# A change to a kernel

A Trainium2 kernel in Tile. Each change is traced through the code before it is run; then its result is given, and at the end why.

## The inputs

From the reference program:

~~~python
D_MODEL = 1024
BATCH = 1
SEQ = 512
DEPTH = 2
GRID_W = 64
CTX_LEN = 256
HEAD_DIM = 128
ROPE_THETA = 10000.0
EPS = 1e-6
NEG_INF = -1e30
RET_HEADS = 4
RET_DK = HEAD_DIM
RET_DV = HEAD_DIM
RET_WIDTH = RET_HEADS * RET_DV
RET_CHUNK = 128
ATT_Q_HEADS = 4
ATT_KV_HEADS = 2
ATT_GROUP = ATT_Q_HEADS // ATT_KV_HEADS
ATT_WIDTH = ATT_Q_HEADS * HEAD_DIM
ATT_KV_WIDTH = ATT_KV_HEADS * HEAD_DIM
WINDOW = 128
ATT_BLOCK = 128
EVEN_SPLITS = (RET_WIDTH, 2 * RET_WIDTH, 3 * RET_WIDTH, 4 * RET_WIDTH, 4 * RET_WIDTH + ATT_WIDTH, 4 * RET_WIDTH + ATT_WIDTH + ATT_KV_WIDTH)
EVEN_IN = 4 * RET_WIDTH + ATT_WIDTH + 2 * ATT_KV_WIDTH
EVEN_OUT = RET_WIDTH + ATT_WIDTH
HG_DK = 128
HG_HEADS = D_MODEL // HG_DK
HG_DV = D_MODEL // HG_HEADS
HG_FWIDTH = HG_HEADS * HG_DK
HG_VWIDTH = HG_HEADS * HG_DV
HG_CHUNK = 16
ODD_SPLITS = (HG_FWIDTH, 2 * HG_FWIDTH, 3 * HG_FWIDTH, 3 * HG_FWIDTH + HG_VWIDTH)
ODD_IN = 3 * HG_FWIDTH + 2 * HG_VWIDTH
MOE_GROUPS = 4
MOE_TOP_K = 2
~~~

The reference program's inputs, by name, type and shape:

~~~text
x: float32 [1, 512, 1024]
c: float32 [1, 1024]
ctx: float32 [1, 256, 1024]
c_ctx: float32 [1024]
ada_w: float32 [2, 1024, 6144]
ada_b: float32 [2, 6144]
norm_w: float32 [2, 2, 1024]
final_norm_w: float32 [1024]
ev_w_in: float32 [1, 1024, 3072]
ev_w_out: float32 [1, 1024, 1024]
ret_decay_raw: float32 [1, 2, 4]
att_sink: float32 [1, 4]
od_w_in: float32 [1, 1024, 5120]
od_w_out: float32 [1, 1024, 1024]
hg_lb_logits: float32 [2, 1024]
hg_norm_w: float32 [1, 128]
moe_wg: float32 [2, 1024, 4]
moe_bg: float32 [2, 4]
moe_we: float32 [2, 4, 1024, 8]
moe_be: float32 [2, 4, 8]
moe_w1: float32 [2, 32, 1024, 512]
moe_w3: float32 [2, 32, 1024, 512]
moe_w2: float32 [2, 32, 512, 1024]
~~~

## The kernel

This version passes the check below. Parts that the changes do not touch are left out, as marked.

~~~python
import math
from contextlib import ExitStack
import numpy as np
import concourse.bass as bass
import concourse.tile as tile
from concourse import mybir
F32 = mybir.dt.float32
F16 = mybir.dt.float16
BF = mybir.dt.bfloat16
I32 = mybir.dt.int32
AF = mybir.ActivationFunctionType
ALU = mybir.AluOpType
AX = mybir.AxisListType
PSUM = bass.MemoryType.PSUM
DRAM = bass.MemoryType.DRAM
D = 1024
NCTX = 256
NX = 512
NT = 768
SCALE = 128 ** -0.5
EPS = 1e-6
NE = 32
CAP = 96
NOV = 16
NCOL = NE + NOV
BIG = 1.0e6
WS = 2.0 ** 10
HS = 2.0 ** 5
YS = (2.0 ** 4, 2.0 ** 2)
UN = 1.0 / (WS * HS)
QS = 2.0 ** 4
PS = 2.0 ** 10
CONST_COLS = {}
def const_arrays():
    out = {}
    def put(group, name, a):
        a = np.asarray(a, np.float32)
        parts = out.setdefault(group, [])
        CONST_COLS[name] = (group, sum(p.shape[1] for p in parts), a.shape[1])
        parts.append(a)
    p = np.arange(128)
    rows = lambda a: np.tile(np.asarray(a)[None, :], (128, 1))
# ... lines 43 to 51 left out
    col = np.tile(np.arange(64, dtype=np.float32), 8)
# ... lines 53 to 68 left out
CONSTS = const_arrays()
class Kern:
    def __init__(s, ctx, tc, A):
        s.tc, s.nc, s.A, s.ctx = tc, tc.nc, A, ctx
        s.dbg = {k[4:]: v for k, v in A.items() if k.startswith("dbg_")}
        s.tog = 0
    def dump(s, name, view_out, tile_ap):
        if name in s.dbg:
            s.nc.gpsimd.dma_start(view_out(s.dbg[name]), tile_ap)
    def copy(s, out, in_, scale=None):
        s.tog ^= 1
        if s.tog:
            s.nc.scalar.activation(out, in_, AF.Copy, scale=1.0 if scale is None else scale)
        elif scale is None:
            s.nc.vector.tensor_copy(out, in_)
        else:
            s.nc.vector.tensor_scalar(out, in_, scale, None, op0=ALU.mult)
    def pool(s, name, bufs=1, side=None, psum=False):
        kw = dict(space=PSUM) if psum else {}
        return s.tc.tile_pool(name=name, bufs=bufs, side=side, reuse_waits="tile", **kw)
    def wtile(s, name):
        s.wn += 1
        r = s.rings[s.wn % len(s.rings)]
        return r.tile([128, 2048], F32, tag="w", name=name)
# ... lines 93 to 105 left out
    def wsplit(s, views, shape, pool, name="ws", raw=None, v=None, late=False):
# ... lines 107 to 109 left out
        hi = pool.tile([128, 2048], F16, tag=name + "h", name=name + "h").rearrange("p (a b) -> p a b", a=a)
        lo = pool.tile([128, 2048], F16, tag=name + "l", name=name + "l").rearrange("p (a b) -> p a b", a=a)
# ... lines 112 to 118 left out
    def mm(s, ps, lhsT, rhs, first, last):
        return s.nc.tensor.matmul(ps, lhsT, rhs, start=first, stop=last)
    def pace(s, ins, after, wait=True):
        cl = mybir.DependencyClass.Sync if wait else mybir.DependencyClass.NoSync
        s.tc.add_manual_dep(ins.ins, after.ins.name, mybir.DependencyInfo(cl, mybir.DependencyReason.DATA), reason="pace")
    def mm3(s, ps, L, R, f, first, last):
        fl, fr = f
        s.mm(ps, fl(L[0]), fr(R[0]), first, False)
        s.mm(ps, fl(L[0]), fr(R[1]), False, False)
        return s.mm(ps, fl(L[1]), fr(R[0]), False, last)
    def build(s):
        nc, tc, A, ctx = s.nc, s.tc, s.A, s.ctx
        s.const = ctx.enter_context(s.pool("const"))
        s.rings = [ctx.enter_context(s.pool("ring", bufs=4, side="right"))]
        s.wn = 0
        s.dram = ctx.enter_context(tc.tile_pool(name="dram", bufs=1, space=DRAM))
        s.small = ctx.enter_context(s.pool("small", bufs=3))
        s.xres = s.dram.tile([NT, D], F32, name="xres")
        s.xmid = [s.dram.tile([NT, D], F32, name=f"xmid{i}") for i in range(2)]
        s.h2d = [s.dram.tile([NT, D], F32, name=f"h2d{i}") for i in range(2)]
        s.yd = [s.dram.tile([2 * NT, D], F32, name=f"yd{i}") for i in range(2)]
        s.modd = [[s.dram.tile([8, 512], F32, name=f"modd{l}_{g}") for g in range(3)] for l in range(2)]
# ... lines 141 to 147 left out
    def cload(s, group, pool, q):
        n = CONSTS[group].shape[1]
        t = pool.tile([128, n], F32, name="c" + group)
        q.dma_start(t, s.A[group])
        for k, (g, o, w) in CONST_COLS.items():
            if g == group:
                s.C[k] = t[:, o:o + w]
    def consts(s, ps):
# ... lines 156 to 158 left out
        s.mhalf = s.const.tile([128, 8], F32, name="mhalf")
        nc.gpsimd.memset(s.mhalf, -0.5)
        rows = s.adap.tile([128, 128], F32, name="vrows")
# ... lines 162 to 170 left out
        s.vfm = s.const.tile([128, 128], F32, name="vfm")
        t = ps.tile([128, 512], F32, tag="g", name="vps")
        nc.tensor.transpose(t[:, :128], rows, s.ident)
        nc.vector.tensor_copy(s.vfm, t[:, :128])
        s.cT = s.adap.tile([128, 8, 2, 16], F32, name="cT")
        sc = s.adap.tile([128, 16], F32, name="silc")
# ... lines 177 to 180 left out
    def ada(s, l, g, ps):
        nc, A = s.nc, s.A
        def rows(dst, src, n):
            for j in range(n):
                nc.gpsimd.dma_start(dst[32 * j:32 * j + 32], src[:, j * 512:(j + 1) * 512].to_broadcast([32, 512]))
        ab = s.adap.tile([128, 512], F32, name="adab")
        rows(ab, A["ada_b"][l:l + 1, 2048 * g:2048 * g + 2048], 4)
        if g == 2:
            nb = s.adap.tile([128, 512], F32, name="adan")
            rows(nb, A["norm_w"][l, 1:2], 2)
        pt = ps.tile([128, 512], F32, tag="a", name="adaps")
# ... lines 192 to 197 left out
        m = s.adap.tile([128, 512], F32, name="modr")
        nc.vector.tensor_tensor(m, pt, ab, op=ALU.add)
        if g == 0:
            t = ps.tile([128, 512], F32, tag="a", name="modt")
            for cb in range(4):
                nc.tensor.transpose(t[:, cb * 128:(cb + 1) * 128], m[:, cb * 128:(cb + 1) * 128], s.ident)
            fm = s.const.tile([128, 2, 2, 8], F32, name=f"modfm{l}")
            tv = t.rearrange("p (cb part j r) -> p part j cb r", cb=4, part=2, j=2)
            nw = s.small.tile([128, 8], F32, name="nwh", bufs=1)
# ... lines 207 to 214 left out
        else:
# ... lines 216 to 218 left out
            t = ps.tile([128, 512], F32, tag="a", name="modt")
# ... lines 220 to 222 left out
            s.modr[l][g] = s.const.tile([128, 2 - l, 8], F32, name=f"modr{l}{g}")
# ... lines 224 to 226 left out
    def ada_half(s, hf, ps):
        nc, A = s.nc, s.A
        ab = s.adap.tile([128, 512], F32, tag=("adab", "adan")[hf], name="adah")
# ... lines 230 to 233 left out
        pt = ps.tile([128, 512], F32, tag="a", name="adaps")
# ... lines 235 to 244 left out
        m = s.adap.tile([128, 512], F32, tag="modr", name="modh")
        nc.vector.tensor_tensor(m, pt, ab, op=ALU.add)
        t = ps.tile([128, 512], F32, tag="a", name="modt")
        for cb in range(4):
            s.ada_end = nc.tensor.transpose(t[:, cb * 128:(cb + 1) * 128], m[:, cb * 128:(cb + 1) * 128], s.ident)
        if hf == 0:
            s.modfm[0] = s.const.tile([128, 2, 2, 8], F32, name="modfm0")
            s.nwh = s.small.tile([128, 8], F32, name="nwh", bufs=1)
# ... lines 253 to 255 left out
        u = s.small.tile([128, 2, 4, 2], F32, name="adau", bufs=2)
# ... lines 257 to 263 left out
    def ada_steps(s, ps, groups):
        for l, g in groups:
            yield from s.ada(l, g, ps)
    def mod_bc(s, l, part, st, pool, tag, q=None):
        t = pool.tile([128, D], F32, tag=tag, name=tag, bufs=1)
        g, pp = divmod(part, 2)
        src = s.modd[l][g].rearrange("(j st) n -> st j n", st=2)[st:st + 1, 2 * pp:2 * pp + 2]
        (q or s.nc.gpsimd).dma_start(t.rearrange("p (j n) -> p j n", j=2), src.to_broadcast([128, 2, 512]))
        return t
    def rstd(s, xt, junk, eng=None):
        nc = s.nc
        ss = s.small.tile([128, 1], F32, name="ss", bufs=4)
        nc.scalar.activation(junk, xt, AF.Square, accum_out=ss)
        v = s.small.tile([128, 1], F32, name="vv", bufs=4)
        (eng or nc.vector).tensor_scalar(v, ss, 1.0 / D, EPS, op0=ALU.mult, op1=ALU.add)
        r = s.small.tile([128, 1], F32, name="rr", bufs=4)
        nc.gpsimd.tensor_tensor(r, v, s.mhalf[:, 0:1], op=ALU.pow)
        return r
    def transpose8(s, dst, src, ps, tag):
        for hf in range(2):
            t = ps.tile([128, 512], F32, tag=tag, name="tp")
            for c in range(4):
                k = hf * 4 + c
                s.nc.tensor.transpose(t[:, c * 128:(c + 1) * 128], src[:, k * 128:(k + 1) * 128], s.ident)
            s.copy(dst(hf), t.rearrange("p (c n) -> p c n", c=4))
    def modulate(s, l, xn, hT, ks):
        nc = s.nc
        fm = s.modfm[l]
        for st, c0, c1 in ((0, NCTX, NT), (1, 0, NCTX)):
            for k in ks:
                sc, sh = fm[:, 1, st, k:k + 1], fm[:, 0, st, k:k + 1]
                nc.scalar.activation(hT[0][:, k, c0:c1], xn[:, k, c0:c1], AF.Identity, scale=sc, bias=sh)
                nc.vector.tensor_scalar(xn[:, k, c0:c1], xn[:, k, c0:c1], sc, sh, op0=ALU.mult, op1=ALU.add)
                nc.vector.tensor_tensor(hT[1][:, k, c0:c1], xn[:, k, c0:c1], hT[0][:, k, c0:c1], op=ALU.subtract)
    def halves(s, pool, shape, name, bufs=1):
        return [pool.tile(shape, F16, tag=name + x, name=name + x, bufs=bufs) for x in "hl"]
    def split_to(s, dst, src, scale):
        s.nc.scalar.activation(dst[0], src, AF.Copy, scale=scale)
        s.nc.vector.scalar_tensor_tensor(dst[1], src, scale, dst[0], op0=ALU.mult, op1=ALU.subtract)
    def proj_fm(s, ps, w, c0, hT, t0, t1):
        p = ps.tile([128, 512], F32, tag="g", name="px")[:, :t1 - t0]
        for k in range(8):
            s.mm3(p, w, hT, (lambda a: a[:, k, c0:c0 + 128], lambda a: a[:, k, t0:t1]), k == 0, k == 7)
        return p
    def proj_tm(s, ps, hT, t, ws, n):
        p = ps.tile([128, 512], F32, tag="g", name="pv")[:, :n]
        m = 8 // len(ws)
        for k in range(8):
            s.mm3(p, hT, ws[k // m], (lambda a: a[:, k, t * 128:(t + 1) * 128], lambda a: a[:, k % m]), k == 0, k == 7)
        return p
    def even(s):
        nc, tc, A = s.nc, s.tc, s.A
        with ExitStack() as es:
            pa = es.enter_context(s.pool("ev"))
            mid, es2 = ExitStack(), ExitStack()
            psp = es.enter_context(s.pool("evps", psum=True))
            class PS:
                def tile(_, shape, dt, tag, name):
                    return psp.tile(shape, dt, tag=tag, name=name, bufs={"g": 2, "s": 3, "t": 1, "o": 1, "a": 1}[tag])
# ... lines 323 to 326 left out
            proj = ExitStack()
            pwo = es2.enter_context(s.pool("evwo", side="right"))
            hT = s.halves(proj.enter_context(s.pool("evH", side="right")), [128, 8, NT], "hT")
            pw = mid.enter_context(s.pool("evwt", bufs=2))
            stage = ExitStack()
            st_ = stage.enter_context(s.pool("evstage", bufs=2))
            xnT = st_.tile([128, 8, NT], F32, name="xnT", bufs=1)
# ... lines 334 to 338 left out
            def x_tile(i, t):
                xt = st_.tile([128, D], F32, name="xt", bufs=5)
                nc.sync.dma_start(xt, s.src_rows(0, t))
                r = s.rstd(xt, junk[:, i * D:(i + 1) * D])
                nc.vector.tensor_scalar(xt, xt, r, None, op0=ALU.mult)
                s.transpose8(lambda hf: xnT[:, hf * 4:hf * 4 + 4, t * 128:(t + 1) * 128], xt, ps, "s")
# ... lines 345 to 360 left out
            sink = s.const.tile([128, 2, 4], F32, name="sink")
            nc.sync.dma_start(sink[:, 0], A["att_sink"].to_broadcast([128, 4]))
            lg = s.const.tile([128, 8], F32, name="lg")
# ... lines 364 to 367 left out
            def rope(dst, px):
                rot = wk.tile([128, 512], F32, name="rot")
                for q in range(4):
                    o = q ^ 1
                    nc.scalar.activation(rot[32 * q:32 * q + 32], px[32 * o:32 * o + 32], AF.Copy)
                nc.vector.tensor_tensor(rot, rot, s.C["ropes"], op=ALU.mult)
                t1 = wk.tile([128, 512], F32, name="t1")
                nc.vector.tensor_tensor(t1, px, s.C["ropec"], op=ALU.mult)
                nc.vector.tensor_tensor(t1, t1, rot, op=ALU.add)
                s.split_to(dst, t1, 1.0)
            def roped(w, c0, dst):
                rope([x[:, NCTX:] for x in dst], s.proj_fm(ps, w, c0, hT, NCTX, NT))
                s.split_to([x[:, :NCTX] for x in dst], s.proj_fm(ps, w, c0, hT, 0, NCTX), UN * QS)
# ... lines 381 to 398 left out
            lgx = s.const.tile([128, 3, 4], F32, name="lgx")
# ... lines 400 to 402 left out
            dl = ph.tile([128, 896], F32, name="dl")
# ... lines 404 to 410 left out
            for h in range(4):
# ... lines 412 to 422 left out
                gt = wk.tile([128, 1280], F32, tag="gt", name="gt")
# ... lines 424 to 428 left out
                if h == 3:
                    proj.close()
                    pool = es2.enter_context(s.pool("evwo2", side="right"))
                    wo[0][0] = s.wsplit(None, [4, 512], pool, "wo00", v=s.wo_load(wov, 0, 0))
                    raws = [s.wo_load(wov, a, 1) for a in range(2)]
                    def last():
                        wo[1] = [s.wsplit(None, [4, 512], pool, f"wo{a}1", v=raws[a], late=True) for a in range(2)]
# ... lines 436 to 440 left out
    def attend(s, g, b, aq, ak, av, y, sink, wk, ps):
# ... lines 442 to 444 left out
        mx = s.small.tile([128, 2, 2], F32, name="amx")
        sb = wk.tile([128, 2, 640], F32, tag="A", name="asb")
        pc = ps.tile([128, 512], F32, tag="s", name="spc")
        for hh in range(2):
            qb = lambda a: a[:, hh, b * 128:(b + 1) * 128]
            s.mm3(pc[:, hh * 256:hh * 256 + 256], aq, ak, (qb, lambda a: a[:, g, :NCTX]), True, True)
            if nl:
                sp = ps.tile([128, 512], F32, tag="s", name="sp")
# ... lines 453 to 460 left out
        ng = s.small.tile([128, 2], F32, name="ang")
        sc = SCALE / QS ** 2
        nc.vector.scalar_tensor_tensor(ng, mx[:, :, 1], -sc, sink[:, 1, 2 * g:2 * g + 2], op0=ALU.mult, op1=ALU.min)
        es = s.small.tile([128, 2], F32, name="aes")
        nc.vector.tensor_tensor(es, ng, sink[:, 0, 2 * g:2 * g + 2], op=ALU.add)
        nc.scalar.activation(es, es, AF.Exp)
        sm = s.small.tile([128, 2, 2], F32, name="asm")
        n = nl * 128 + 256
# ... lines 469 to 474 left out
        den = s.small.tile([128, 2], F32, name="aden")
        nc.vector.tensor_tensor(den, sm[:, :, 1], es, op=ALU.add)
        if nl:
            nc.vector.tensor_tensor(den, den, sm[:, :, 0], op=ALU.add)
# ... lines 479 to 482 left out
        pt = wk.tile([128, 2, 5, 256], F16, tag="gt", name="apt")
        pt = [pt[:, 0], pt[:, 1]]
        for i0 in range(0, len(kbs), 2):
            m_ = min(2, len(kbs) - i0)
            tp = ps.tile([128, 512], F32, tag="t", name="atp")
# ... lines 488 to 492 left out
        o = ps.tile([128, 512], F32, tag="o", name="ao")
# ... lines 494 to 497 left out
    def retain(s, h, qk, v, gt, y, lg, lgx, dl, wk, ps, step, last):
        nc = s.nc
        strips = wk.tile([128, 1536], F32, tag="A", name="strips")
# ... lines 501 to 507 left out
        e1 = wk.tile([128, 2, 128], F32, name="e1", bufs=1)
# ... lines 509 to 516 left out
        for ctx_, q0, n, tiles, tag in ((0, NCTX, NX, (0, 1, 2, 3, 4, 5), "o"), (1, 0, NCTX, (0, 1), "t")):
            o = ps.tile([128, 512], F32, tag=tag, name="ro")[:, :n]
            for i, J in enumerate(tiles):
                sp = ps.tile([128, 512], F32, tag="s", name="rs")[:, :n]
# ... lines 521 to 526 left out
                a = wk.tile([128, 512], F32, name="t1")[:, :n]
                nc.vector.scalar_tensor_tensor(a, sp, SCALE / QS, d, op0=ALU.mult, op1=ALU.mult)
                a2 = [x[:, :n] for x in s.halves(wk, [128, 512], "ra", bufs=3)]
                s.split_to(a2, a, 1.0)
                s.mm3(o, v, a2, (lambda x: x[:, J, h * 128:(h + 1) * 128], lambda x: x), i == 0, i == len(tiles) - 1)
                if i % 2:
                    step()
            sq = wk.tile([128, 512], F32, name="t1")[:, :n]
            nc.scalar.activation(sq, o, AF.Square, scale=QS ** -2)
            ms = ps.tile([128, 512], F32, tag="s", name="rms")[:, :n]
# ... lines 537 to 543 left out
        for q0, n, o, sq in parts:
            nc.scalar.activation(sq, sq, AF.Exp, scale=-0.5)
            t = wk.tile([128, 512], F32, name="rot")[:, :n]
# ... lines 547 to 549 left out
    def src_rows(s, l, t):
        A = s.A
        if l == 0:
            return A["ctx"][0, t * 128:(t + 1) * 128] if t < 2 else A["x"][0, (t - 2) * 128:(t - 1) * 128]
        return s.xres[t * 128:(t + 1) * 128]
    def wo_load(s, w_out, a, b):
        wv = w_out.rearrange("(k p) n -> p k n", p=128)
        return s.wload(wv[:, a * 4:a * 4 + 4, b * 512:(b + 1) * 512], [4, 512])
    def route_prep(s, l, streams, ps, tag):
# ... lines 559 to 565 left out
        for st in streams:
            V.tensor_tensor(q, wge, s.modr[l][1][:, st][:, :, None].to_broadcast([128, 8, 36]), op=ALU.mult)
            V.tensor_reduce(red, q.rearrange("p k n -> p n k"), axis=AX.X, op=ALU.add)
            lb = ps.tile([128, 512], F32, tag=tag, name="lb")[:, :36]
            s.mm(lb, s.C["ones"], red, True, True)
            s.bgm[st] = s.const.tile([128, 36], F32, tag="bgm", name="bgm", bufs=2)
            V.scalar_tensor_tensor(s.bgm[st], lb, 128.0, bge, op0=ALU.mult, op1=ALU.add)
    def mix_out(s, l, y, yc0, wo, tiles, ks, ps, tags):
        nc, tc, A = s.nc, s.tc, s.A
        T = len(tiles)
        un = 1.0 / (WS * YS[l])
        with ExitStack() as es:
            R = s.route_state(l, T)
            with ExitStack() as es2:
# ... lines 580 to 582 left out
                wge = bp.tile([128, 8, 36], F32, name="wge")
# ... lines 584 to 586 left out
                for j, (n, b) in enumerate(order):
                    t = tiles[n]
                    i, c0, st = t - (6 - T), t * 128 - yc0, int(t < 2)
                    if b == 0:
                        if n == 0 or st != int(tiles[n - 1] < 2):
                            m2, m4, m3 = [s.mod_bc(l, part, st, bp, f"m{part}") for part in (2, 4, 3)]
                        xrs[n] = wk.tile([128, D], F32, name="oxr")
# ... lines 594 to 597 left out
                    p = ps.tile([128, 512], F32, tag=tags["po"][j % 3], name="po")
# ... lines 599 to 608 left out
                    xT = wk.tile([128, 8, 128], F32, name="oxT", bufs=1)
                    for hf in range(2):
                        tp = ps.tile([128, 512], F32, tag=tags["tp"], name="tp")
# ... lines 612 to 615 left out
                    lp = ps.tile([128, 512], F32, tag=tags["lp"], name="lp")
                    for k in range(8):
                        s.mm(lp[:, :36], xT[:, k], wge[:, k], k == 0, k == 7)
                    r = s.rstd(xr, wk.tile([128, D], BF, tag="r12", name="ojk", bufs=1))
                    h2 = wk.tile([128, D], F32, name="oh2", bufs=1)
                    nc.vector.scalar_tensor_tensor(h2, xr, r, m4, op0=ALU.mult, op1=ALU.mult)
                    hp = wk.tile([128, D], F32, name="ohp", bufs=1)
# ... lines 623 to 627 left out
    def route_state(s, l, T):
        nc = s.nc
        c = lambda shape, nm, dt=F32: s.const.tile(shape, dt, tag=nm, name=f"{nm}{l}")
        R = dict(l=l, T=T, oh=c([128, T, 2, 32], "roh"), pos=c([128, T, 2], "rpos"), gate=c([128, T, 2], "rgate"),
                 cb=c([128, 2 * T + 1, 32], "rcb", BF), tab=[])
        nc.gpsimd.memset(R["cb"][:, T], 0.0)
        if l == 0:
            s.tri = s.const.tile([128, 2, 128], BF, name="tri")
            nc.gpsimd.tensor_tensor(s.tri[:, 0], s.C["ltri"], s.ident, op=ALU.subtract)
            nc.gpsimd.memset(s.tri[:, 1], 1.0)
        s.R = R
        return R
    def route_tile(s, R, m, i, lp, r, bgm, wk, ps):
        nc, V, C = s.nc, s.nc.vector, s.C
        T = R["T"]
        oh, pos, gate, cb = R["oh"][:, i], R["pos"][:, i], R["gate"][:, i], R["cb"]
        n = [0]
        def tl(shape, dt=F32, bufs=2):
            n[0] += 1
            return wk.tile(shape, dt, name=f"r{n[0]}", bufs=bufs)
        L = tl([128, 36])
        V.scalar_tensor_tensor(L, lp[:, :36], r, bgm, op0=ALU.mult, op1=ALU.add)
        G, E = L[:, 0:4], L[:, 4:36]
# ... lines 651 to 670 left out
        pp = ps.tile([128, 512], F32, tag=R["tags"]["lp"], name="pp")[:, :32]
# ... lines 672 to 692 left out
        if m == 0:
            R["ps"] = [ps.tile([128, 512], F32, tag=t, name="tab" + t)[:, :96] for t in R["tags"]["tab"]]
        sl = tl([128, 2, 2, 128], bufs=1)
        for g, nm in enumerate(("p64", "p32")):
            for k in range(2):
                V.tensor_scalar(sl[:, g, k], C[nm], pos[:, k:k + 1], None, op0=ALU.is_equal)
                s.mm(R["ps"][g], sl[:, g, k], rhs[:, k].rearrange("p a b -> p (a b)"), m == 0 and k == 0, m == T - 1 and k == 1)
    def table(s, R, tp, g, n, wk, name):
        nc, V = s.nc, s.nc.vector
        tv = tp.rearrange("p (a b) -> p a b", a=3)
        mul, half = ((2.0, "half"), (4.0, "quart"))[g]
        z = wk.tile([128, 2, n], F32, tag="r8" if name == "m" else "tz" + name, name="tz" + name, bufs=2 if name == "m" else 1)
        V.tensor_scalar(z, tv[:, 0:2], 0.0, BIG, op0=ALU.is_equal, op1=ALU.mult)
        u = wk.tile([128, 2, n], F32, tag="r8" if name == "m" else "tu" + name, name="tu" + name, bufs=2 if name == "m" else 1)
        V.tensor_scalar(u, tv[:, 0:2], mul, s.C[half], op0=ALU.mult, op1=ALU.add)
        ix = s.const.tile([128, 2, n], I32, name=f"ix{name}{g}{R['l']}")
        V.tensor_tensor(ix, u, z, op=ALU.add)
        gt = s.const.tile([128, n], F32, name=f"gt{name}{g}{R['l']}")
        nc.scalar.activation(gt, tv[:, 2], AF.Copy)
        return ix, gt
    def tables(s, R, ps, wk):
        R["tab"] = [s.table(R, R["ps"][g], g, 32, wk, "m") for g in range(2)]
        T = R["T"]
        pp = ps.tile([128, 512], F32, tag=R["tags"]["lp"], name="cnt")[:, :32]
        s.mm(pp, s.tri[:, 1], R["cb"][:, 2 * T], True, True)
        R["tot"] = s.const.tile([128, 32], F32, tag="tot", name=f"tot{R['l']}")
        s.nc.vector.tensor_copy(R["tot"], pp)
        R["fl"] = s.const.tile([128, 32], I32, tag="fl", name=f"fl{R['l']}")
        s.nc.vector.tensor_scalar(R["fl"], R["tot"], 64.0, None, op0=ALU.is_gt)
    def overflow(s, R, mp, bank):
        nc, V, C = s.nc, s.nc.vector, s.C
        T, l = R["T"], R["l"]
        J = 2 * T
        n = [0]
        def tl(shape, dt=F32):
            n[0] += 1
            return mp.tile(shape, dt, name=f"o{n[0]}")
        def tt(o, a, b, op):
            V.tensor_tensor(o, a, b, op=op)
        tot = R["tot"]
        pkf = R["pos"].rearrange("p t k -> p (t k)")
        ohf = R["oh"].rearrange("p t k e -> p (t k) e")
        ge = tl([128, J, 8])
        tt(ge, pkf[:, :, None].to_broadcast([128, J, 8]), C["capm"][:, None, :].to_broadcast([128, J, 8]), ALU.is_ge)
        jj = tl([128, J])
        V.tensor_reduce(jj, ge, axis=AX.X, op=ALU.add)
        slot = tl([128, J])
        V.scalar_tensor_tensor(slot, jj, -float(CAP), pkf, op0=ALU.mult, op1=ALU.add)
        oe = tl([128, 32, 8])
        tt(oe, tot[:, :, None].to_broadcast([128, 32, 8]), C["capm"][:, None, :].to_broadcast([128, 32, 8]), ALU.is_gt)
        ov = tl([128, 3, 32])
        V.tensor_reduce(ov[:, 0], oe, axis=AX.X, op=ALU.add)
        V.tensor_tensor_scan(ov[:, 1], C["all1"][:, :32], ov[:, 0], 0.0, ALU.mult, ALU.add)
        tt(ov[:, 2], ov[:, 1], ov[:, 0], ALU.subtract)
        ob = C["iota48"][:, None, 0:NOV].to_broadcast([128, 32, NOV])
        om = tl([128, 2, 32, NOV])
        tt(om[:, 0], ob, ov[:, 2, :, None].to_broadcast([128, 32, NOV]), ALU.is_ge)
        tt(om[:, 1], ob, ov[:, 1, :, None].to_broadcast([128, 32, NOV]), ALU.is_lt)
        tt(om[:, 0], om[:, 0], om[:, 1], ALU.mult)
        tt(om[:, 0], om[:, 0], C["iota48"][:, 0:32, None].to_broadcast([128, 32, NOV]), ALU.mult)
        oef = tl([128, NOV])
        V.tensor_reduce(oef, om[:, 0].rearrange("p e b -> p b e"), axis=AX.X, op=ALU.add)
        oi = s.const.tile([128, NOV + 1], I32, name=f"oi{l}")
        V.tensor_copy(oi[:, 0:NOV], oef)
        V.tensor_copy(oi[:, NOV:NOV + 1], ov[:, 1, 31:32])
        tmp = tl([128, J, 32])
        tt(tmp, ohf, ov[:, None, 2].to_broadcast([128, J, 32]), ALU.mult)
        oc = tl([128, J])
        V.tensor_reduce(oc, tmp, axis=AX.X, op=ALU.add)
        tt(oc, oc, jj, ALU.add)
        j0 = tl([128, J])
        V.tensor_scalar(j0, jj, 0.0, None, op0=ALU.is_gt)
        tt(oc, oc, j0, ALU.mult)
        o16 = tl([128, J, NOV])
        tt(o16, C["iota48"][:, None, 1:NOV + 1].to_broadcast([128, J, NOV]), oc[:, :, None].to_broadcast([128, J, NOV]),
           ALU.is_equal)
        rhs = tl([128, J, 3, NOV])
        tv = C["tok6" if T == 6 else "tok4"][:, :4 * T].rearrange("p (j a) -> p j a", a=2)
        for i in range(2):
            tt(rhs[:, :, i], o16, tv[:, :, i:i + 1].to_broadcast([128, J, NOV]), ALU.mult)
        gf = R["gate"].rearrange("p t k -> p (t k)")
        tt(rhs[:, :, 2], o16, gf[:, :, None].to_broadcast([128, J, NOV]), ALU.mult)
        R["otab"] = []
        for g, nm in enumerate(("p64", "p32")):
            sl = mp.tile([128, J, 128], F32, name="osl")
            tt(sl, C[nm][:, None, :].to_broadcast([128, J, 128]), slot[:, :, None].to_broadcast([128, J, 128]), ALU.is_equal)
            tp = bank[:, 128 + 128 * g:128 + 128 * g + 3 * NOV]
            for j in range(J):
                s.mm(tp, sl[:, j], rhs[:, j].rearrange("p a b -> p (a b)"), j == 0, j == J - 1)
            R["otab"].append(s.table(R, tp, g, NOV, mp, f"o{g}"))
        R["oi"] = oi
    def moe(s, l):
        nc, tc, A = s.nc, s.tc, s.A
        ntok = (6, 4)[l] * 128
        w1 = A["moe_w1"][l].rearrange("e (p k) n -> e p k n", p=128)
        w3 = A["moe_w3"][l].rearrange("e (p k) n -> e p k n", p=128)
        w2 = A["moe_w2"][l].rearrange("e (k p) n -> e p k n", p=128)
        hv = [s.h2d[l][:ntok].rearrange("t (h n) -> (t h) n", h=m) for m in (2, 4)]
        yv = [s.yd[l][:2 * ntok].rearrange("t (h n) -> (t h) n", h=m) for m in (2, 4)]
        with ExitStack() as es:
            rb = es.enter_context(s.pool(f"ringb{l}", bufs=(2, 3)[l], side="right"))
            ra = es.enter_context(s.pool(f"ringa{l}", bufs=4, side="right"))
            rc = es.enter_context(s.pool(f"ringc{l}", side="right")) if l == 0 else rb
            mp = es.enter_context(s.pool(f"moe{l}"))
            wk = es.enter_context(s.pool(f"moew{l}", bufs=2))
            pst = es.enter_context(s.pool(f"moet{l}", bufs=2, psum=True))
            psa = es.enter_context(s.pool(f"moea{l}", bufs=3, psum=True))
            pso = es.enter_context(s.pool(f"moeo{l}", psum=True))
            psy = es.enter_context(s.pool(f"moey{l}", bufs=2, psum=True))
            NG = 4
            hg = []
            for i in range(NG):
                a = mp.tile([128, 512], F32, name=f"hga{i}")
                b = mp.tile([128, 256], F32, name=f"hgb{i}")
                nc.gpsimd.memset(a, 0.0)
                nc.gpsimd.memset(b, 0.0)
                hg.append((a, b))
            scat, turn, chain, gathers = [], [0], [], []
            ahead = [-1, -1, -2, -2] + [[0, 0, 1, 1, 2, 2, 3, 3, 5, 5], [0, 0, 0, 1, 1, 1, 2, 2, 3, 3]][l]
            def columns(e):
                return [(ix[:, 0, e:e + 1], ix[:, 1, e:e + 1], gt[:, e:e + 1]) for ix, gt in s.R["tab"]]
            def gather(e, cols):
                for g, m in ((0, 2), (1, 4)):
                    i = nc.gpsimd.indirect_dma_start(
                        out=hg[e % NG][g], out_offset=None, in_=hv[g],
                        in_offset=bass.IndirectOffsetOnAxis(ap=cols[g][0], axis=0),
                        bounds_check=ntok * m - 1, oob_is_err=False)
                    if e in (0, 1):
                        tc.keep_in_program_order(i)
                    gathers.append(i)
            def scatter(yt, cols, g):
                m = (2, 4)[g]
                i = nc.gpsimd.indirect_dma_start(
                    out=yv[g], out_offset=bass.IndirectOffsetOnAxis(ap=cols[g][1], axis=0),
                    in_=yt, in_offset=None, bounds_check=2 * ntok * m - 1, oob_is_err=False)
                for j in (scat if len(scat) < 2 * NE else scat[:2 * NE - 2] + scat[2 * NE:]):
                    tc.declare_no_dep(i.ins, j.ins, reason="other rows")
                scat.append(i)
            def at(wv, e, k0, k1):
                if isinstance(e, int):
                    return wv[e, :, k0:k1]
                return wv[bass.ds(e, 1), :, k0:k1].rearrange("a p k n -> (a p) k n")
            def wdma(e, dst, src):
                x = nc.sync.dma_start(dst, src)
                if isinstance(e, int):
                    if chain:
                        s.pace(x, chain[-1], False)
                    if len(chain) < len(ahead):
                        if ahead[len(chain)] >= 0:
                            s.pace(x, s.marks[ahead[len(chain)]])
                        elif ahead[len(chain)] == -2:
                            s.pace(x, s.oxr1, True)
                    elif len(chain) < len(ahead) + 2:
                        s.pace(x, gathers[3])
                    chain.append(x)
            def load13(e):
                r = []
                for a in range(2):
                    t = (ra, ra, ra, ra, rb, rb, rc)[turn[0] % 7].tile([128, 2, 4, 512], F32, name="mw")
                    turn[0] += 1
                    for i, wv in enumerate((w1, w3)):
                        wdma(e, t[:, i], at(wv, e, 4 * a, 4 * a + 4))
                    r.append(t)
                return r
            def load2(e):
                r = [s.wtile("mw").rearrange("p (a b) -> p a b", a=2) for _ in range(2)]
                for a in range(2):
                    wdma(e, r[a], at(w2, e, 2 * a, 2 * a + 2))
                return r
            def xpose(e, g):
                n = (4, 2)[g]
                x = wk.tile([128, n, 128], F32, name="xa" if g == 0 else "xb")
                t = pst.tile([128, 512], F32, tag="t", name="xt")
                for c in range(n):
                    i = nc.tensor.transpose(t[:, c * 128:(c + 1) * 128], hg[e % NG][g][:, c * 128:(c + 1) * 128], s.ident)
                    if e < 2:
                        tc.keep_in_program_order(i)
                v = t[:, :n * 128].rearrange("p (c n) -> p c n", c=n)
                if g == 0:
                    nc.scalar.activation(x, v, AF.Copy)
                else:
                    nc.vector.tensor_copy(x, v)
                return x
            zero = mp.tile([128, 256], BF, name="zero")
            nc.gpsimd.memset(zero, 0.0)
            def when(e, work, out):
                if e not in flag:
                    flag[e] = nc.values_load(s.R["fl"][0:1, e:e + 1], engines=[mybir.EngineType.PE], min_val=0, max_val=1)
                with tc.If(flag[e] > 0) as c:
                    work()
                with c.Else():
                    s.mm(out[:, :256], zero[:, :128], zero, True, True)
            def up_a(w, x):
                pa = psa.tile([128, 512], F32, tag="a", name="pa")
                for k in range(8):
                    wt = w[k // 4][:, :, k % 4]
                    for h in range(2):
                        s.mm(pa[64 * h:64 * h + 64], x[:, k % 4, 64 * (k // 4):64 * (k // 4) + 64],
                             wt[:, :, h * 256:h * 256 + 256], k == 0, k == 7)
                return pa
            def up_b(pb, w, x):
                for k in range(8):
                    wt = w[k // 4][:, :, k % 4]
                    for q in range(4):
                        s.mm(pb[32 * q:32 * q + 32, :256], x[:, k % 2, 32 * (k // 2):32 * (k // 2) + 32],
                             wt[:, :, q * 128:q * 128 + 128], k == 0, k == 7)
            def gate(g, p, c0, n):
                nc.scalar.activation(g[:, c0:c0 + n], p[:, :n], AF.Silu)
                nc.vector.tensor_tensor(g[:, c0:c0 + n], g[:, c0:c0 + n], p[:, n:2 * n], op=ALU.mult)
            def gxpose(g):
                t = pst.tile([128, 512], F32, tag="t", name="gt")
                for c in range(3):
                    nc.tensor.transpose(t[:, c * 128:(c + 1) * 128], g[:, c * 128:(c + 1) * 128], s.ident)
                gT = wk.tile([128, 384], F32, name="gT")
                nc.vector.tensor_copy(gT, t[:, :384])
                return gT
            def down_a(w, gT, cols):
                ya = psy.tile([128, 512], F32, tag="y", name="ya")
                for f in range(4):
                    wt = w[f // 2][:, f % 2]
                    lh = gT[:, (f % 2) * 128 + 64 * (f // 2):(f % 2) * 128 + 64 * (f // 2) + 64]
                    for h in range(2):
                        s.mm(ya[64 * h:64 * h + 64], lh, wt[:, h * 512:h * 512 + 512], f == 0, f == 3)
                sa = wk.tile([128, 512], F32, name="sa")
                if l == 0:
                    nc.scalar.activation(sa, ya, AF.Copy, scale=cols[0][2])
                else:
                    nc.vector.scalar_tensor_tensor(sa, ya, cols[0][2], m5a, op0=ALU.mult, op1=ALU.mult)
                scatter(sa, cols, 0)
            def down_b(yb, w, gT):
                for f in range(4):
                    wt = w[f // 2][:, f % 2]
                    for q in range(4):
                        s.mm(yb[32 * q:32 * q + 32, :256], gT[:, 256 + 32 * f:288 + 32 * f], wt[:, q * 256:q * 256 + 256], f == 0, f == 3)
            def tail_b(yb, cols):
                sb = wk.tile([128, 256], F32, name="sb")
                if l == 0:
                    nc.vector.tensor_scalar(sb, yb[:, :256], cols[1][2], None, op0=ALU.mult)
                else:
                    nc.vector.scalar_tensor_tensor(sb, yb[:, :256], cols[1][2], m5b, op0=ALU.mult, op1=ALU.mult)
                scatter(sb, cols, 1)
            pbt = lambda: psa.tile([128, 512], F32, tag="a", name="pb")
            ybt = lambda: psy.tile([128, 512], F32, tag="y", name="yb")
            flag = {}
            gather(0, columns(0))
            gather(1, columns(1))
            if l == 1:
                m5a, m5b = mp.tile([128, 512], F32, name="m5a"), mp.tile([128, 256], F32, name="m5b")
                for t, m in ((m5a, 2), (m5b, 4)):
                    n = D // m
                    for i in range(m):
                        src = s.modd[1][2][4 + 2 * (i * n // 512):5 + 2 * (i * n // 512), i * n % 512:i * n % 512 + n]
                        s.pace(nc.gpsimd.dma_start(t[128 // m * i:128 // m * (i + 1)], src.to_broadcast([128 // m, n])), gathers[3], False)
            w2t = [load2(0), load2(1)]
            w13 = [load13(0), load13(1), load13(2)]
            xs = {0: [xpose(0, 0), xpose(0, 1)]}
            g, pb, yb, gT = {}, {}, {}, {}
            for e in range(NE + 1):
                if e < NE:
                    if e + 2 < NE:
                        gather(e + 2, columns(e + 2))
                    if 0 < e < NE - 2:
                        w13.append(load13(e + 2))
                    if e > 1:
                        w2t.append(load2(e))
                if e:
                    gate(g[e - 1], pb[e - 1], 256, 128)
                if e < NE:
                    pa = up_a(w13[e], xs[e][0])
                if e:
                    gT[e - 1] = gxpose(g[e - 1])
                if e + 1 < NE:
                    xs[e + 1] = [xpose(e + 1, 0), xpose(e + 1, 1)]
                if e < NE:
                    g[e] = wk.tile([128, 384], F32, name="gg")
                    gate(g[e], pa, 0, 256)
                if e > 1:
                    tail_b(yb[e - 2], columns(e - 2))
                if e:
                    down_a(w2t[e - 1], gT[e - 1], columns(e - 1))
                if e < NE:
                    pb[e] = pbt()
                    when(e, lambda: up_b(pb[e], w13[e], xs[e][1]), pb[e])
                if e:
                    yb[e - 1] = ybt()
                    when(e - 1, lambda: down_b(yb[e - 1], w2t[e - 1], gT[e - 1]), yb[e - 1])
                if e == 8:
                    s.overflow(s.R, mp, pso.tile([128, 512], F32, name="ov"))
                if e == 16:
                    nov = nc.values_load(s.R["oi"][0:1, NOV:NOV + 1], min_val=0, max_val=NOV)
            tail_b(yb[NE - 1], columns(NE - 1))
            if l == 1:
                big = lambda pool: pool.tile([128, 2, 4, 512], F32, name="mw").rearrange("p a b c -> p (a b c)")
                fin = s.final_load(big(ra), big(ra))
            else:
                s.vraw = s.vload(0)
            with tc.For_i(0, nov, 1) as o:
                cols = []
                for ix, gt in s.R["otab"]:
                    c = wk.tile([128, 2], I32, name="ocol")
                    nc.vector.tensor_copy(c[:, 0:1], ix[:, 0, bass.ds(o, 1)])
                    nc.vector.tensor_copy(c[:, 1:2], ix[:, 1, bass.ds(o, 1)])
                    g = wk.tile([128, 1], F32, name="ogate")
                    nc.vector.tensor_copy(g, gt[:, bass.ds(o, 1)])
                    cols.append((c[:, 0:1], c[:, 1:2], g))
                e = nc.values_load(s.R["oi"][0:1, bass.ds(o, 1)], engines=[mybir.EngineType.SP], min_val=0, max_val=NE - 1)
                gather(NE, cols)
                w, wd = load13(e), load2(e)
                pa = up_a(w, xpose(NE, 0))
                xb, p = xpose(NE, 1), pbt()
                up_b(p, w, xb)
                gg = wk.tile([128, 384], F32, name="gg")
                gate(gg, pa, 0, 256)
                gate(gg, p, 256, 128)
                t = gxpose(gg)
                down_a(wd, t, cols)
                p = ybt()
                down_b(p, wd, t)
                tail_b(p, cols)
            if l == 1:
                s.final(fin, big(ra), big(ra), big(rb))
    def combine_load(s, l, t, wk, ntok):
        nc = s.nc
        r = [wk.tile([128, D], F32, name=n, bufs=b) for n, b in (("cxm", 3), ("cy0", 3), ("cy1", 3))]
        x = t if l == 0 else t + 2
        nc.sync.dma_start(r[1], s.yd[l][t * 128:(t + 1) * 128])
        nc.sync.dma_start(r[2], s.yd[l][ntok + t * 128:ntok + (t + 1) * 128])
        nc.sync.dma_start(r[0], s.xmid[l][x * 128:(x + 1) * 128])
        return r
    def combine(s, tiles, m5=None, eng=None, pin=False):
        nc = s.nc
        xm, y0, y1 = tiles
        i = (eng or nc.gpsimd).tensor_tensor(y0, y0, y1, op=ALU.add)
        if pin:
            s.tc.keep_in_program_order(i)
        if m5 is not None:
            i = nc.vector.tensor_tensor(y0, y0, m5, op=ALU.mult)
            if pin:
                s.tc.keep_in_program_order(i)
        nc.vector.tensor_tensor(y0, y0, xm, op=ALU.add)
        return y0
    def vload(s, b):
        win = s.A["od_w_in"][0].rearrange("(k p) n -> p k n", p=128)
        return [s.wload(win[:, 4 * a:4 * a + 4, 3072 + 512 * b:3584 + 512 * b], [4, 512]) for a in range(2)]
    def odd(s):
        nc, tc, A = s.nc, s.tc, s.A
        V = nc.vector
        with ExitStack() as es:
            pa = es.enter_context(s.pool("od"))
            mid, es2, proj = ExitStack(), ExitStack(), ExitStack()
            psp = es.enter_context(s.pool("odps", psum=True))
            class PS:
                def tile(_, shape, dt, tag, name):
                    return psp.tile(shape, dt, tag=tag, name=name, bufs={"g": 3, "s": 2, "t": 2, "o": 1}[tag])
            ps = PS()
            y = s.halves(pa, [128, 8, NX], "oyT")
            pw = es2.enter_context(s.pool("odwt", bufs=4, side="right"))
            hT = s.halves(proj.enter_context(s.pool("odH", side="right")), [128, 8, NT], "hT")
            win = A["od_w_in"][0].rearrange("(k p) n -> p k n", p=128)
            ph = mid.enter_context(s.pool("odh"))
            v = ph.tile([128, 6, D], F32, name="ov")
            fm = s.modfm[1]
            with s.pool("odstage", bufs=2) as st_:
                vweights = lambda raws: [s.wsplit(None, [4, 512], pw, v=v_) for v_ in raws]
                with tc.manual_schedule(engines={mybir.EngineType.SP}):
                    wv = vweights(s.vraw)
                    m5 = [s.mod_bc(0, 5, 1, st_, "m5_1", nc.sync)]
                    cl = [s.combine_load(0, 0, st_, NT)]
                    cl.append(s.combine_load(0, 1, st_, NT))
                    wv1 = vweights(s.vload(1))
                    m5 = [s.mod_bc(0, 5, 0, st_, "m5_0", nc.sync)] + m5
                    cl.append(s.combine_load(0, 2, st_, NT))
                for t in range(6):
                    sti = 0 if t >= 2 else 1
                    if t < 3:
                        cl.append(s.combine_load(0, t + 3, st_, NT))
                    xt = s.combine(cl[t], m5[sti], nc.gpsimd if t else V, t == 1)
                    if t >= 2:
                        nc.gpsimd.dma_start(s.xres[t * 128:(t + 1) * 128], xt)
                    xn = st_.tile([128, D], F32, name="xn")
                    r = s.rstd(xt, xn)
                    nc.scalar.activation(xn, xt, AF.Copy, scale=r)
                    for hf in range(2):
                        tp = ps.tile([128, 512], F32, tag="t", name="tp")
                        for c in range(4):
                            k = hf * 4 + c
                            nc.tensor.transpose(tp[:, c * 128:(c + 1) * 128], xn[:, k * 128:(k + 1) * 128], s.ident)
                        h32 = st_.tile([128, 4, 128], F32, name="h32")
                        bc = lambda part: fm[:, part, sti, 4 * hf:4 * hf + 4, None].to_broadcast([128, 4, 128])
                        hs = [x[:, 4 * hf:4 * hf + 4, t * 128:(t + 1) * 128] for x in hT]
                        V.tensor_tensor(h32, tp.rearrange("p (c n) -> p c n", c=4), bc(1), op=ALU.mult)
                        V.tensor_tensor(h32, h32, bc(0), op=ALU.add)
                        nc.scalar.activation(hs[0], h32, AF.Copy)
                        V.tensor_tensor(hs[1], h32, hs[0], op=ALU.subtract)
                    for b, w in enumerate((wv, wv1)):
                        nc.scalar.activation(v[:, t, b * 512:b * 512 + 512], s.proj_tm(ps, hT, t, w, 512), AF.Copy, scale=UN)
            wk = mid.enter_context(s.pool("odw"))
            lb = ph.tile([128, 7, 8], F32, name="lb")
            l0, l1 = s.vfm[:, 56:64], s.vfm[:, 64:72]
            V.tensor_tensor(lb[:, 0], l0, l1, op=ALU.max)
            V.tensor_tensor(lb[:, 1], l0, lb[:, 0], op=ALU.subtract)
            V.tensor_tensor(lb[:, 2], l1, lb[:, 0], op=ALU.subtract)
            nc.scalar.activation(lb[:, 1:3], lb[:, 1:3], AF.Exp)
            V.tensor_tensor(lb[:, 1], lb[:, 1], lb[:, 2], op=ALU.add)
            V.reciprocal(lb[:, 1], lb[:, 1])
            V.tensor_tensor(lb[:, 3], lb[:, 1], lb[:, 2], op=ALU.mult)
            V.tensor_scalar(lb[:, 4], lb[:, 3], -0.5, 0.5, op0=ALU.mult, op1=ALU.add)
            V.tensor_scalar(lb[:, 5], lb[:, 3], 0.5, 0.5, op0=ALU.mult, op1=ALU.add)
            V.tensor_scalar(lb[:, 6], lb[:, 4], -1.0, None, op0=ALU.mult)
            rst = ph.tile([128, 6, 128], F32, name="rst")
            V.memset(rst, 1.0)
            V.memset(rst[:, :, 0:1], 0.0)
            s.rst = rst.rearrange("p a b -> p (a b)")
            for h in range(8):
                def wpair(c0, c1):
                    return s.wsplit([win[:, :, c + h * 128:c + h * 128 + 128] for c in (c0, c1)], [8, 256], pw)
                wz = wpair(1024, 2048)
                wq = wpair(0, 4096)
# ... lines 1111 to 1115 left out
                sg = wk.tile([128, 2, NT], F32, name="sig", bufs=2)
# ... lines 1117 to 1119 left out
                gs = wk.tile([128, NX], F32, name="gs", bufs=2)
# ... lines 1121 to 1123 left out
                q = wk.tile([128, NX], F32, name="q", bufs=2)
                V.tensor_scalar(q, s.proj_fm(ps, wq, 0, hT, NCTX, NT), UN, None, op0=ALU.mult)
                if h == 7:
                    proj.close()
                    pool = es2.enter_context(s.pool("odwo", side="right"))
                    raws = [s.wo_load(wov, a, 1) for a in range(2)]
                    def last():
                        wo[1] = [s.wsplit(None, [4, 512], pool, f"wo{a}1", v=raws[a], late=True) for a in range(2)]
# ... lines 1132 to 1135 left out
    def hgrn(s, h, q, sg, gs, v, y, lb, wk, ps, last):
        nc = s.nc
        V = nc.vector
        R2 = range(2)
        lf = wk.tile([128, 2, NT], F32, tag="lk", name="lf")
# ... lines 1141 to 1143 left out
        a = wk.tile([128, 2, NT], F32, name="a")
# ... lines 1145 to 1147 left out
        kp = wk.tile([128, 2, NT], F32, tag="lk", name="kp")
        ge = wk.tile([128, 2, 6], F32, name="ge", bufs=2)
# ... lines 1150 to 1159 left out
        qp = wk.tile([128, 2, NX], F32, name="qp")
        nc.scalar.activation(qp, al, AF.Exp)
        V.tensor_tensor(qp, qp, q2, op=ALU.mult)
        eq = wk.tile([128, 2, 1024], F32, name="eq")
        ek = wk.tile([128, 2, 1024], F32, name="ek")
        def sides(d, n):
            hn = n // 2
            return (slice(hn, n), slice(0, hn), hn - 1) if d == 0 else (slice(0, hn), slice(hn, n), hn)
# ... lines 1168 to 1192 left out
        sps = [ps.tile([128, 512], F32, tag="s", name="hs") for d in R2]
# ... lines 1194 to 1209 left out
        for d in R2:
            sp = sps[d]
            am = wk.tile([128, 4, 128], F32, tag="am", name="am", bufs=2)
# ... lines 1213 to 1215 left out
            kt = wk.tile([128, 5, 128], F32, name="kt", bufs=1)
            for i0, m in ((0, 4), (4, 1)):
                tp = ps.tile([128, 512], F32, tag="t", name="ktp")
# ... lines 1219 to 1222 left out
            S = wk.tile([128, 5, 128], F32, name="S", bufs=2)
            for i in range(5):
                t = order[i]
                u = ps.tile([128, 512], F32, tag="t", name="u")[:, :128]
# ... lines 1227 to 1235 left out
        o = ps.tile([128, 512], F32, tag="o", name="ho")
# ... lines 1237 to 1241 left out
        sq = wk.tile([128, 512], F32, tag="am", name="hsq", bufs=2)
        nc.scalar.activation(sq, o, AF.Square)
        ms = ps.tile([128, 512], F32, tag="s", name="hms")
# ... lines 1245 to 1250 left out
        s.split_to([x[:, h] for x in y], gs, 0.5 * UN * YS[1])
    def final_load(s, a, b):
        q = s.nc.sync
        xm = a.rearrange("p (t d) -> p t d", t=4)
        for t in range(4):
            q.dma_start(xm[:, t], s.xmid[1][(t + 2) * 128:(t + 3) * 128])
        fw = b[:, D:2 * D]
        q.dma_start(fw, s.A["final_norm_w"].rearrange("(a d) -> a d", a=1).to_broadcast([128, D]))
        return xm, fw
    def final(s, fin, a, b, c):
        nc = s.nc
        xm, fw = fin
        y0, y1, o = [x.rearrange("p (t d) -> p t d", t=4) for x in (a, b, c)]
        yv = s.yd[1][:2 * NX].rearrange("(k t p) d -> k p t d", k=2, p=128)
        for k, y in ((0, y0), (1, y1)):
            for t in range(4):
                nc.sync.dma_start(y[:, t], yv[k, :, t])
        for t in range(4):
            (nc.gpsimd if t % 2 else nc.vector).tensor_tensor(y0[:, t], y0[:, t], xm[:, t], op=ALU.add)
        rs = []
        for t in range(4):
            nc.vector.tensor_tensor(y0[:, t], y0[:, t], y1[:, t], op=ALU.add)
            rs.append(s.rstd(y0[:, t], o[:, t], nc.gpsimd))
        for t in range(4):
            nc.vector.scalar_tensor_tensor(o[:, t], y0[:, t], rs[t], fw, op0=ALU.mult, op1=ALU.mult)
            nc.sync.dma_start(s.A["out"][0, t * 128:(t + 1) * 128], o[:, t])
def body(tc, A):
    with ExitStack() as ctx:
        Kern(ctx, tc, A).build()
_INS = ['x', 'c', 'ctx', 'c_ctx', 'ada_w', 'ada_b', 'norm_w', 'final_norm_w', 'ev_w_in', 'ev_w_out', 'ret_decay_raw',
        'att_sink', 'od_w_in', 'od_w_out', 'hg_lb_logits', 'hg_norm_w',
        'moe_w1', 'moe_w3', 'moe_w2']
def layouts(inputs):
    we = np.asarray(inputs["moe_we"]).transpose(0, 2, 1, 3).reshape(2, D, 32)
    wge = np.concatenate([np.asarray(inputs["moe_wg"]), we], 2).reshape(2, 8, 128, 36).transpose(0, 2, 1, 3)
    bge = np.concatenate([np.asarray(inputs["moe_bg"]), np.asarray(inputs["moe_be"]).reshape(2, 32)], 1)
    return {**CONSTS, "wge": np.ascontiguousarray(wge), "bge": np.ascontiguousarray(bge)}
def kernel(**inputs):
# ... lines 1289 to 1295 left out
    for k, a in arrays.items():
        A[k[3:]] = nc.dram_tensor(k, a.shape, mybir.dt.from_np(a.dtype), kind="ExternalInput").ap()
    A["out"] = nc.dram_tensor("out0", (1, NX, D), F32, kind="ExternalOutput").ap()
# ... lines 1299 to 1303 left out
~~~

## The check

Each version is built for the chip and then run in the instruction-level simulator with its race detector on. The run must end, and the outputs must be finite and agree with the reference within bounds. A version can fail by a data race, a semaphore race, a deadlock, NaN or inf, wrong values, a read of memory that it has not written, or a refusal by the build. The simulator fills memory that was never written with NaN and refuses most reads of bytes that still belong to an earlier tile. Tile gives a tile its slot at its first write; tiles of one tag take their slots in the order in which the code first writes them, while other ready work may be reordered; a deadlock over slots is found when the kernel is built.

## Change 1, to the kernel above

~~~diff
--- before.py
+++ after.py
@@ -791,8 +791,9 @@
         yv = [s.yd[l][:2 * ntok].rearrange("t (h n) -> (t h) n", h=m) for m in (2, 4)]
         with ExitStack() as es:
             rb = es.enter_context(s.pool(f"ringb{l}", bufs=(2, 3)[l], side="right"))
-            ra = es.enter_context(s.pool(f"ringa{l}", bufs=4, side="right"))
-            rc = es.enter_context(s.pool(f"ringc{l}", side="right")) if l == 0 else rb
+            ra = es.enter_context(s.pool(f"ringa{l}", bufs=(4, 3)[l], side="right"))
+            rc = es.enter_context(s.pool(f"ringc{l}", side="right"))
+            ring = [ra] * (4, 3)[l] + [rb] * (2, 3)[l] + [rc]
             mp = es.enter_context(s.pool(f"moe{l}"))
             wk = es.enter_context(s.pool(f"moew{l}", bufs=2))
             pst = es.enter_context(s.pool(f"moet{l}", bufs=2, psum=True))
@@ -808,7 +809,7 @@
                 nc.gpsimd.memset(b, 0.0)
                 hg.append((a, b))
             scat, turn, chain, gathers = [], [0], [], []
-            ahead = [-1, -1, -2, -2] + [[0, 0, 1, 1, 2, 2, 3, 3, 5, 5], [0, 0, 0, 1, 1, 1, 2, 2, 3, 3]][l]
+            ahead = [-1, -1, -2, -2] + [[0, 0, 1, 1, 2, 2, 3, 3, 5, 5, 5, 5], [0, 0, 0, 1, 1, 1, 3, 3, 3, 3, 3, 3]][l]
             def columns(e):
                 return [(ix[:, 0, e:e + 1], ix[:, 1, e:e + 1], gt[:, e:e + 1]) for ix, gt in s.R["tab"]]
             def gather(e, cols):
@@ -848,7 +849,7 @@
             def load13(e):
                 r = []
                 for a in range(2):
-                    t = (ra, ra, ra, ra, rb, rb, rc)[turn[0] % 7].tile([128, 2, 4, 512], F32, name="mw")
+                    t = ring[turn[0] % 7].tile([128, 2, 4, 512], F32, name="mw")
                     turn[0] += 1
                     for i, wv in enumerate((w1, w3)):
                         wdma(e, t[:, i], at(wv, e, 4 * a, 4 * a + 4))
@@ -1010,7 +1011,7 @@
                 down_b(p, wd, t)
                 tail_b(p, cols)
             if l == 1:
-                s.final(fin, big(ra), big(ra), big(rb))
+                s.final(fin, big(ra), big(rb), big(rb))
     def combine_load(s, l, t, wk, ntok):
         nc = s.nc
         r = [wk.tile([128, D], F32, name=n, bufs=b) for n, b in (("cxm", 3), ("cy0", 3), ("cy1", 3))]
~~~

### Trace

1. The hunks in order.
   - Pools: for `l == 1`, `ra` goes from 4 to 3 buffers, and `rc` becomes its own one-buffer pool instead of an alias of `rb`. A list `ring` is built. All three pools carry tiles named `mw`.
   - `ahead`: two entries are appended for `l == 0` (5, 5). For `l == 1` the tail 1, 1, 1, 2, 2, 3, 3 becomes 1, 1, 1, 3, 3, 3, 3, 3, 3.
   - `load13`: the pool is now chosen by `ring[turn[0] % 7]`.
   - `final`: its operands become `big(ra), big(rb), big(rb)` instead of `big(ra), big(ra), big(rb)`.

2. Ring contents. For `l == 0`, `ring` is `[ra]*4 + [rb]*2 + [rc]`, the old tuple entry for entry. For `l == 1` it is ra, ra, ra, rb, rb, rb, rc, where the old tuple with `rc = rb` was ra, ra, ra, ra, rb, rb, rb. Both lists have 7 entries, so `% 7` never leaves the list.

3. Space. One `[128, 2, 4, 512]` F32 tile is 16384 bytes per partition. For `l == 1`, the old total was (3 + 4) * 16384 = 114688. The new one is (3 + 3 + 1) * 16384 = 114688. There is no growth, and `l == 0` is unchanged. The stack order on the right side is rb, ra, rc, closed by the one `ExitStack`.

4. Pacing. Chain numbers are 0-3 for `load2(0)` and `load2(1)`, 4-7 for `load13(0)`, 8-11 for `load13(1)` and 12-15 for `load13(2)`. Could the added entries index a missing mark or form a cycle? `ahead` had 14 entries and now has 16, so DMAs 14 and 15 wait on `s.marks[5]` or `s.marks[3]` instead of `gathers[3]`. Both mark indices were already used in the same layer by the old lists. DMAs 16 and 17, the first of `load13(3)` at `e == 1`, now take `gathers[3]`, which `gather(1, columns(1))` appended earlier. The lines that fill `marks` are left out, but no new index is asked of them. These waits only time the loads; the data reads through `w[...]` keep their tracked dependencies. That closes.

5. Static loop, `l == 1`. Expert e uses turns 2e and 2e+1.
   - First trips: turns 0-5 take ra, ra, ra, rb, rb, rb. At `e == 1`, `load13(3)` takes turn 6 (rc) and turn 7 (ra), the latter reusing the slot of turn 0, whose expert 0 ends in `up_b` at `e == 0`.
   - Middle, `e == 10`: `load13(12)` takes turn 24 (24 % 7 = 3, rb) and turn 25 (rb). Their predecessors are turns 17 and 18 of experts 8 and 9, both finished.
   - Last: `e == 29` loads expert 31 with turns 62 (rc) and 63 (ra).
   
   Each pool reuses a slot after exactly seven turns, so six or seven live tiles fit. No trouble here.

6. After the static loop `turn[0]` is 64. For `l == 1` the next line is `fin = s.final_load(big(ra), big(ra))`. Its DMAs write `xm` into the first tile and `fw = b[:, D:2 * D]` into the second. Both are read only in `s.final(fin, ...)`, after the `For_i`. Expert 31's turn 63 and earlier ra tiles free their slots without needing `fin`, so these two get slots; two of ra's three are then held across the loop.

7. Overflow loop. Does `load13(e)` fit beside `fin`? Its two tiles use turn 64 (64 % 7 = 1) and turn 65 (65 % 7 = 2). `ring[1]` and `ring[2]` are both ra for `l == 1`. The body is traced once at build, so this choice does not depend on `nov`. Demand on ra is `xm`, `fw`, `w[0]` and `w[1]`: four live tiles against three slots. Before the change ra had four.

8. Can either loop tile finish before the other needs its slot? `w[0]` is read by `up_a` for k 0-3, and again by `up_b(p, w, xb)` after `up_a` has read `w[1]` for k 4-7. In the order of the code those later `w[0]` reads follow matmuls on `w[1]`. If TensorE keeps that order, `w[0]` is not released before `w[1]` is written. The `fin` tiles are released only after `final` reads `xm` and `fw`, which stands after the loop. The first write of `w[1]` thus waits for a slot held by tiles whose release lies behind that write: a closed cycle.

9. Remaining place: `final`. `big(ra)` would be the third ra tile beside `fin`, and two `big(rb)` fit three rb slots. The counts suit that call, yet the loop comes earlier. Layer 0 holds no `fin`; its loop takes ra turns 1 and 2 from four slots and closes.

10. Forecast: the slot cycle in layer 1's overflow loop is certain on every schedule, since no order yields a fourth ra slot. It is found when the kernel is built, ahead of any numerical or race check. The pacing and space changes raise no competing fault.

Verdict before the run: it deadlocks (chance of passing: 3 in 100).

### Result

The version deadlocked.

~~~text
DeadlockException: Deadlock detected!
Tile mw_17884 (needed by I-17846, BassTileLoopBlock from kernel.py::990) is waiting for a slot of tag 'mw' (without tag= or offset=, a tile's tag is its name) of pool 'ringa1' (bufs=3); only 2 of that tag's slots are held (by mw_17839, mw_17840), but this control-flow block can't start until as many are free as its body uses.
If the tiles on a line above must be live at the same time, raise bufs= for their tag or give some of them another tag.
  line 1300, in kernel: with tile.TileContext(nc) as tc:
~~~

## Trying a fix

Step 7 already found this fault. mw_17839 and mw_17840 are its two `fin` tiles, held in `ringa1` (bufs=3). The refused BassTileLoopBlock I-17846, at kernel.py::990, is its overflow loop, whose body needs two `ra` slots while one is free.

~~~diff
--- before.py
+++ after.py
@@ -985,5 +985,5 @@
             if l == 1:
                 big = lambda pool: pool.tile([128, 2, 4, 512], F32, name="mw").rearrange("p a b c -> p (a b c)")
-                fin = s.final_load(big(ra), big(ra))
+                fin = s.final_load(big(ra), big(rc))
             else:
                 s.vraw = s.vload(0)
~~~

`xm` holds one of three `ra` slots, leaving two for turns 64 and 65. `fw` holds the only `rc` slot, which the loop does not use; turn 62 of expert 31 frees it without needing `fw`. `final` then needs two `ra` and two `rb` slots, both within three. No space is added. The remaining risk is a pacing fault on left-out `marks` lines or an ordering fault that the deadlock hid, so a pass is likely. Chance of passing: 90 in 100.

The patched version passed the check.

The run confirms that the loop's two `ra` tiles fit once `fw` lies in `rc`; it was not run on a chip. The patch cures the fault for the check and keeps the pools, `ring` and `ahead`. With one `rc` buffer, the load of `fw` waits for expert 31's last read of turn 62's tile. Advancing `turn[0]` by two before the loop, so that its tiles come from `rb`, is another place (not run).

## Why change 1 failed

The deciding rule comes from the message: a block "can't start until as many are free as its body uses". Tiles that live across the loop and that its body does not use therefore count in full against the body's need. Before the change, `final_load(big(ra), big(ra))` stood beside a four-buffer `ra`, which left exactly two slots for the body.

On a chip. The build stops while the instructions are being ordered, so no program exists and nothing reaches a chip.

The trace in hindsight. The forecast was right, and step 7 decided it: "four live tiles against three slots".

Step 8 names the wrong waiter: "The first write of `w[1]` thus waits for a slot". By the message the whole loop block waits before it starts. The closed cycle through the `fin` tiles is the same.

Step 4 rests on left-out lines for `marks`. The patched version keeps the `ahead` lists and passes, which settles that doubt for the simulator's check.

To carry over. When a change lowers `bufs` of a pool used inside a Tile loop, or alters which of its tiles are held across the loop or taken in the body, add the tiles held across the loop to the slots its body takes from that tag, with the ring index at its real value on entry. Where tiles that the body does not use are held across the loop, the sum must not exceed `bufs`.
